# A change to a kernel

A Trainium2 kernel in Tile. Each change is traced through the code before it is run; then its result is given, and at the end why.

## The inputs

From the reference program:

~~~python
D_MODEL = 1024
BATCH = 1
SEQ = 2048
DEPTH = 1
CTX_LEN = 256
GRID_W = 64
HEAD_SIZE = 64
N_HEADS_A = 16
WIDTH_A = N_HEADS_A * HEAD_SIZE
WIDTH_B = D_MODEL
CONV_K = 31
LORA_W = 64
LORA_A = 64
RWKV_COLS = 3 * WIDTH_A + 2 * LORA_W + 2 * LORA_A
IN_COLS = RWKV_COLS + WIDTH_A + 2 * WIDTH_B + WIDTH_B + 2 * D_MODEL
MOD_COLS = 3 * D_MODEL
NORM_EPS = 1e-6
LNX_EPS = 64e-5
LN_EPS = 1e-5
kernel_name = 'bidir_rwkv7_conformer_hybrid_dit'
_first_inputs = setup_inputs
_narrow_inputs = setup_inputs
~~~

The reference program's inputs, by name, type and shape:

~~~text
x: float32 [1, 2048, 1024]
c: float32 [1, 1024]
ctx: float32 [1, 256, 1024]
c_ctx: float32 [1024]
norm_w: float32 [1, 1024]
w_mod: float32 [1, 1024, 3072]
b_mod: float32 [1, 3072]
w_in: float32 [1, 1024, 9472]
mu_shift: float32 [1, 3328]
w0: float32 [1, 2, 1024]
w2: float32 [1, 2, 64, 1024]
a0: float32 [1, 2, 1024]
a2: float32 [1, 2, 64, 1024]
k_k: float32 [1, 1024]
k_a: float32 [1, 1024]
r_k: float32 [1, 16, 64]
lnx_w: float32 [1, 1024]
lnx_b: float32 [1, 1024]
conv_w: float32 [1, 31, 1024]
conv_b: float32 [1, 1024]
cln_w: float32 [1, 1024]
cln_b: float32 [1, 1024]
w_proj_a: float32 [1, 1024, 1024]
w_proj_b: float32 [1, 1024, 1024]
w_out: float32 [1, 1024, 1024]
final_norm_w: float32 [1024]
~~~

## The kernel

This version passes the check below. Parts that the changes do not touch are left out, as marked.

~~~python
import math
from contextlib import ExitStack
import concourse.bass as bass
import concourse.tile as tile
from concourse import mybir
from concourse._compat import with_exitstack
from concourse.masks import make_identity
F32 = mybir.dt.float32
F16 = mybir.dt.float16
I32 = mybir.dt.int32
AF = mybir.ActivationFunctionType
ALU = mybir.AluOpType
PSUM = bass.MemoryType.PSUM
DRAM = bass.MemoryType.DRAM
P = 128
NK = 8
D = 1024
TC = 256
TL = 2048
T = TC + TL
L = 64
# ... lines 22 to 25 left out
CONV_K = 31
HALO = CONV_K // 2
LNX_EPS = 64e-5
LN_EPS = 1e-5
NORM_EPS = 1e-6
SEGS = [(0, 256)] + [(TC + 512 * i, 512) for i in range(4)]
C_MU, C_W0, C_A0, C_KK, C_KA, C_RK, C_LW, C_LB, C_CB, C_CLW, C_CLB, C_NW, C_BM, C_CW = (
# ... lines 33 to 39 stand in the diff
FSI = (1, 2, 3, 4)
FEND = 0.82
NWB = 6
NGB = 2
@with_exitstack
def kernel_body(ctx, tc, x, xT, cc, pp, w_in, w_mod, w_lora, w_pa, w_pb, w_out, fnw, bmg, out):
    nc = tc.nc
    V, S, G, PE = nc.vector, nc.scalar, nc.gpsimd, nc.tensor
    def pool(stk, name, bufs, side="left", psum=False):
        kw = dict(space=PSUM) if psum else dict(side=side)
        return stk.enter_context(tc.tile_pool(name=name, bufs=bufs, reuse_waits="tile", **kw))
    cp = ctx.enter_context(tc.tile_pool(name="cp", bufs=1))
    dr = ctx.enter_context(tc.tile_pool(name="dr", bufs=1, space=DRAM))
    bkD = [dr.tile([P, 2, NCH, 2, L], F32, name=f"bkD{p}") for p in range(NPAIR)]
    arD = [dr.tile([P, 2, NCH, 2, L], F32, name=f"arD{p}") for p in range(NPAIR)]
    vD = [dr.tile([P, 2, T], F32, name=f"vD{p}") for p in range(NPAIR)]
    boD = [dr.tile([P, TL], F32, name=f"boD{p}") for p in range(NPAIR)]
    gaD = [dr.tile([P, TL], F32, name=f"gaD{p}") for p in range(NPAIR)]
    maD = [dr.tile([P, TL], F32, name=f"maD{p}") for p in range(NPAIR)]
    yaD = [dr.tile([P, TL], F32, name=f"yaD{p}") for p in range(NPAIR)]
    mbD = [dr.tile([P, TL], F32, name=f"mbD{p}") for p in range(NPAIR)]
    zcD = [dr.tile([P, TL], F32, name=f"zcD{p}") for p in range(NPAIR)]
    gbD = [dr.tile([P, TL], F32, name=f"gbD{p}") for p in range(NPAIR)]
    mgD = [dr.tile([P, TL], F32, name=f"mgD{p}") for p in range(NPAIR)]
# ... lines 64 to 69 stand in the diff
    make_identity(nc, ident)
    ones = cp.tile([P, P], F32, name="ones")
    G.memset(ones, 1.0)
    bones = cp.tile([P, P], F32, name="bones")
# ... lines 74 to 79 stand in the diff
        for hh in range(2):
            for tt in range(2):
                m = msk[hh * 64:hh * 64 + 64, d, tt * 64:tt * 64 + 64]
                incl = (d == 0 and tt == 1)
                G.affine_select(out=m, in_=m, compare_op=ALU.is_ge, fill=0.0,
                                base=0 if incl else -1, pattern=[[1, 64]], channel_multiplier=-1)
    par = cp.tile([P, NPP], F32, name="par")
    nc.sync.dma_start(par, pp)
    hpar = cp.tile([P, 58], F32, name="hpar")
    V.tensor_scalar(hpar, par[:, 0:58], 0.5, None, op0=ALU.mult)
    omu = cp.tile([P, 26], F32, name="omu")
    V.tensor_scalar(omu, par[:, C_MU:C_MU + 26], -1.0, 1.0, op0=ALU.mult, op1=ALU.add)
    hka = cp.tile([P, 8], F32, name="hka")
    V.tensor_scalar(hka, par[:, C_KA:C_KA + 8], 0.5, None, op0=ALU.mult)
    oka = cp.tile([P, 8], F32, name="oka")
    V.tensor_scalar(oka, hka, -1.0, 1.0, op0=ALU.mult, op1=ALU.add)
    hkk = cp.tile([P, 8], F32, name="hkk")
    V.tensor_scalar(hkk, par[:, C_KK:C_KK + 8], 0.5, None, op0=ALU.mult)
    hcl = cp.tile([P, 16], F32, name="hcl")
    V.tensor_scalar(hcl, par[:, C_CLW:C_CLW + 16], 0.5, None, op0=ALU.mult)
    eps = cp.tile([P, 3], F32, name="eps")
    G.memset(eps[:, 0:1], NORM_EPS)
    G.memset(eps[:, 1:2], LN_EPS)
    G.memset(eps[:, 2:3], LNX_EPS)
    mk32 = cp.tile([P, 1, 32], F32, name="mk32")
    V.tensor_copy(mk32[0:32, 0, :], msk[0:32, 0, 0:32])
    V.tensor_copy(mk32[32:64, 0, :], msk[32:64, 0, 32:64])
    V.tensor_copy(mk32[64:96, 0, :], msk[64:96, 0, 0:32])
    V.tensor_copy(mk32[96:128, 0, :], msk[96:128, 0, 32:64])
    PL = cp.tile([P, NPAIR, 2, NCH], F32, name="PL")
    mod = cp.tile([P, 16, 2], F32, name="mod")
# ... lines 111 to 122 left out
    def pow2(pool, src, n):
        f = pool.tile([P, n], F32, name="p2f", bufs=2)
        V.tensor_scalar(f, src, 1e-30, 1e30, op0=ALU.max, op1=ALU.min)
        t = pool.tile([P, n], I32, name="p2t", bufs=2)
        V.tensor_scalar(t, f.bitcast(I32), 1, None, op0=ALU.logical_shift_right)
        V.tensor_scalar(t, t, 0x1FC00000, None, op0=ALU.add)
        V.tensor_scalar(t, t, 0x7F800000, None, op0=ALU.bitwise_and)
        t2 = pool.tile([P, n], I32, name="p2x", bufs=2)
        V.tensor_scalar(t2, t, 0x7F800000, None, op0=ALU.bitwise_xor)
        sc = pool.tile([P, 2 * n], F32, name="p2s", bufs=8)
        V.tensor_scalar(sc[:, 0:n], t2.bitcast(F32), 2.0 ** 13, None, op0=ALU.mult)
        V.tensor_scalar(sc[:, n:2 * n], t.bitcast(F32), 2.0 ** -14, None, op0=ALU.mult)
        return sc
    def load_w1(src, wp, wbufs):
        wf = wp.tile([P, NK, P], F32, name="wf", bufs=1)
        nc.sync.dma_start(wf, src)
        ss = wp.tile([P, 1], F32, name="wss", bufs=2)
        if wp is wp1:
            jk = wp.tile([P, NK, P], F16, name="wjk", bufs=1)
        else:
            jk = fp.tile([P, NK, P], F16, name="wjk", tag="f5", bufs=4)
        S.activation(jk, wf, AF.Square, accum_out=ss)
        return wf, wbufs, ss
    def load_w2(st, wp, pspool, tag):
        wf, wbufs, ss = st
        gt = "g" if wp is wp1 and wbufs == NGB else ""
        hi = wp.tile([P, NK, P], F16, name="whi", tag="whi" + gt, bufs=wbufs)
        lo = wp.tile([P, NK, P], F16, name="wlo", tag="wlo" + gt, bufs=wbufs)
        pf = pspool.tile([P, 512], F32, name="pf2", tag=tag)
        PE.matmul(pf[:, 0:1], ones, ss, start=True, stop=True)
        sc = pow2(wp, pf[:, 0:1], 1)
        S.activation(hi, wf, AF.Copy, scale=sc[:, 0:1])
        V.scalar_tensor_tensor(lo, wf, sc[:, 0:1], hi, op0=ALU.mult, op1=ALU.subtract)
        return hi, lo, sc[:, 1:2]
    def load_w(src, wp, pspool, tag, wbufs):
        return load_w2(load_w1(src, wp, wbufs), wp, pspool, tag)
    def mm3(ps, whi, wlo, xhi, xlo):
        for k in range(NK):
            PE.matmul(ps, whi[:, k, :], xhi(k), start=(k == 0), stop=False)
            PE.matmul(ps, whi[:, k, :], xlo(k), start=False, stop=False)
            PE.matmul(ps, wlo[:, k, :], xhi(k), start=False, stop=(k == NK - 1))
    sh_ = ctx.enter_context(ExitStack())
    hp = pool(sh_, "hp", 1)
    hH = hp.tile([P, NK, TL], F16, name="hH")
    hL = hp.tile([P, NK, TL], F16, name="hL")
# ... lines 168 to 173 stand in the diff
    hLc = hc.tile([P, NK, TC], F16, name="hLc")
    wp1 = pool(s1, "wp1", 1)
    p1 = pool(s1, "p1", 1)
    psg = pool(s1, "psg", 3, psum=True)
    psk = pool(s1, "psk", 1, psum=True)
    s0 = ctx.enter_context(ExitStack())
# ... lines 180 to 183 left out
    S.activation(ct0, cs, AF.Tanh, scale=0.5)
    V.scalar_tensor_tensor(ct0, ct0, 1.0, cs, op0=ALU.add, op1=ALU.mult)
    V.tensor_scalar(cs, ct0, 0.5, None, op0=ALU.mult)
# ... lines 187 to 192 left out
    def stats(si):
        t0, w = SEGS[si]
        pq = ps0.tile([P, 512], F32, name="pq")
        for k in range(NK):
            sq = p0.tile([P, 512], F32, name="sq", tag="sx", bufs=3)
            S.activation(sq[:, :w], xts[si][:, k, :w], AF.Square)
            PE.matmul(pq[:, :w], ones, sq[:, :w], start=(k == 0), stop=(k == NK - 1))
        rs = p0.tile([P, 512], F32, name="rs")
        S.activation(rs[:, :w], pq[:, :w], AF.Ln, scale=1.0 / D, bias=eps[:, 0:1])
        S.activation(rs[:, :w], rs[:, :w], AF.Exp, scale=-0.5)
        rss[si] = rs
    def make_h(si):
        t0, w = SEGS[si]
        j = 1 if si == 0 else 0
        xt, rs = xts.pop(si), rss.pop(si)
        dh = hHc if si == 0 else hH[:, :, t0 - TC:t0 - TC + w]
        dl = hLc if si == 0 else hL[:, :, t0 - TC:t0 - TC + w]
        for k in range(NK):
            xs = p0.tile([P, 512], F32, name="xs", tag="sx", bufs=3)
# ... lines 212 to 216 left out
    for nb in range(4):
        pm = ps0.tile([2, 512], F32, name="pm", tag="pq")
# ... lines 219 to 237 left out
    S.activation(hb, modA, AF.Square, scale=46.0, accum_out=hs_[:, 0:1])
# ... lines 239 to 253 left out
    def gate_row():
        for nb in range(2):
            pm = ps0.tile([2, 512], F32, name="pm", tag="pq")
# ... lines 257 to 265 left out
    def gemm(wt, t0, w, pool, tag):
        ps = pool.tile([P, 512], F32, name="pg", tag=tag)
# ... lines 268 to 280 left out
    def unscale(wt, f, pool, bufs=8):
# ... lines 282 to 294 left out
    def load_cols(cts):
        ws = []
        for ct in cts:
            wt = load_w(w_in[ct], wp1, psk, "k", NWB)
# ... lines 299 to 301 left out
    def project(ws, raws, si):
        t0, w = SEGS[si]
        raw = p1.tile([P, 3, 512], F32, name="raw", tag="raw", bufs=2)
        for a, (wt, un, ct) in enumerate(ws):
            pg = gemm(wt, t0, w, psg, "pg")
            S.activation(raw[:, a, :w], pg, AF.Copy, scale=un)
        ed = p1.tile([P, 3, 64], F32, name="ed", bufs=1)
        if 1 <= si <= 3:
            G.tensor_copy(ed[:, :len(ws), :], raw[:, :len(ws), w - 64:w])
        raws[si] = (raw, ed)
    def mix(ws, raws, si):
# ... lines 313 to 315 left out
        Ms = []
        for a, (wt, un, ct) in enumerate(ws):
# ... lines 318 to 341 left out
        for a, (wt, un, ct) in enumerate(ws):
            V.scalar_tensor_tensor(Ms[a][:, :w], sh[:, a, :w], par[:, C_MU + ct:C_MU + ct + 1], Ms[a][:, :w], op0=ALU.mult, op1=ALU.add)
        return Ms
    def use_lora(si, Ms):
# ... lines 346 to 348 left out
        ss = p0.tile([P, 1], F32, name="lss", bufs=2)
        S.activation(lx[:, 0, 0, :w], Ms[1][:, :w], AF.Square, accum_out=ss)
        pf = psk.tile([P, 512], F32, name="pfl", tag="k")
        PE.matmul(pf[:, 0:1], ones, ss, start=True, stop=True)
        sc = pow2(p0, pf[:, 0:1], 1)
# ... lines 354 to 365 left out
    def invert(Asb, A21, stores):
# ... lines 367 to 371 left out
        tmp = pt.tile([P, 256], F32, name="tmp", bufs=1)
        for j in range(31):
            n, r = j + 1, 31 - j
            tv = tmp[:, 0:n * r].rearrange("p (s t) -> p s t", t=r)
            V.tensor_tensor(tv, AU[:, j:j + 1, j + 1:].broadcast_to([P, n, r]), X[:, 0:n, j:j + 1].broadcast_to([P, n, r]), op=ALU.mult)
            V.tensor_tensor(X[:, 0:n, j + 1:], X[:, 0:n, j + 1:], tv, op=ALU.add)
# ... lines 378 to 380 left out
        later.append(lambda: invert2(Asb, A21, DF, stores))
    def invert2(Asb, A21, DF, stores):
        for half in range(2):
            us = slice(16 * half, 16 * half + 16)
            pf = psF.tile([P, 16, 32], F32, name="pf")
            for u in range(16):
                for h in range(2):
                    b0, b1 = h * 64, h * 64 + 32
                    PE.matmul(pf[b1:b1 + 32, u, :], A21[b0:b0 + 32, 16 * half + u, :], DF[b0:b0 + 32, 16 * half + u, :], start=True, stop=True)
            for h in range(2):
                b1 = h * 64 + 32
                S.activation(DF[b1:b1 + 32, us, :], pf[b1:b1 + 32], AF.Copy)
            pf = psF.tile([P, 16, 32], F32, name="pf")
            for u in range(16):
                for h in range(2):
                    b0, b1 = h * 64, h * 64 + 32
                    PE.matmul(pf[b0:b0 + 32, u, :], DF[b1:b1 + 32, 16 * half + u, :], Asb[b1:b1 + 32, 16 * half + u, :], start=True, stop=True)
            for h in range(2):
                b0 = h * 64
                S.activation(A21[b0:b0 + 32, us, :], pf[b0:b0 + 32], AF.Copy)
        for (p, d, c0, n, u0) in stores:
            nc.sync.dma_start(TA[p][:, d, c0:c0 + n, :], Asb[:, u0:u0 + n, :])
            for h in range(2):
                nc.sync.dma_start(TB[p][h, :, d, c0:c0 + n, :], A21[h * 64:h * 64 + 32, u0:u0 + n, :])
    def products(si, p, t0, w, kM, rM, kkh, w2a2, units, ubase):
# ... lines 406 to 412 stand in the diff
        ua = pt.tile([P, 1], F32, name="ua", bufs=2)
        V.tensor_tensor(ua, wsc, lsc[:, SEGS.index((t0, w)):SEGS.index((t0, w)) + 1], op=ALU.mult)
        def lora(ps, q):
            PE.matmul(ps, wlh[:, q, :], lt[:, q, :w], start=True, stop=False)
            PE.matmul(ps, wll[0:64, q, :], lt[0:64, q, :w], start=False, stop=True)
        Asb, A21 = units
        sgs, Eis, tas, kds, bks, ars = [], [], [], [], [], []
        for d in range(2):
# ... lines 421 to 424 left out
            S.activation(tw[:, :w], pw[:, :w], AF.Tanh, scale=uw, bias=hpar[:, C_W0 + ca:C_W0 + ca + 1])
            sg = tt()
            o = 0 if d == 0 else 1
            G.memset(sg[:, :n, (L if d == 0 else 0):(L + 1 if d == 0 else 1)], 0.0)
            V.tensor_scalar(sg[:, :n, o:o + L], c3(tw[:, :w]), 0.5, 0.5, op0=ALU.mult, op1=ALU.add)
            if d == 0:
                V.tensor_tensor_scan(f2(sg)[:, ::-1], f2(smk)[:, ::-1], f2(sg)[:, ::-1], 0.0, op0=ALU.mult, op1=ALU.add)
            else:
                V.tensor_tensor_scan(f2(sg), f2(smb), f2(sg), 0.0, op0=ALU.mult, op1=ALU.add)
            sgs.append(sg)
        for d in range(2):
# ... lines 436 to 439 left out
            S.activation(ta[:, :w], pa[:, :w], AF.Tanh, scale=ua, bias=hpar[:, C_A0 + ca:C_A0 + ca + 1])
            tas.append(ta)
# ... lines 442 to 446 left out
        for d in range(2):
# ... lines 448 to 451 left out
            if d == 0:
                c0 = t0 // L
                V.tensor_copy(PL[:, p, 0, c0:c0 + n], E[:, :n, 0])
                Eb, Ea, Er = E[:, :n, 1:L + 1], Ei[:, :n, 0:L], Ei[:, :n, 1:L + 1]
            else:
                c0 = 0 if t0 == 0 else 4 + (T - (t0 + w)) // L
                V.tensor_copy(PL[:, p, 1, c0:c0 + n][:, ::-1], E[:, :n, L])
                Eb, Ea, Er = E[:, :n, 0:L], Ei[:, :n, 1:L + 1], Ei[:, :n, 1:L + 1]
            bk = pt.tile([P, 8, 2, L], F32, name="bk")
            ar = pt.tile([P, 8, 2, L], F32, name="ar")
            if d == 0:
                o4 = lambda t_, i: t_[:, :n, i, :]
            else:
                o4 = lambda t_, i: t_[:, :n, i, :][:, ::-1, ::-1]
            V.scalar_tensor_tensor(o4(ar, 0), kk, -2.0, Ea, op0=ALU.mult, op1=ALU.mult)
            V.tensor_tensor(o4(bk, 0), c3(ta[:, :w]), Eb, op=ALU.mult)
# ... lines 468 to 475 left out
            for c in range(n):
                for h in range(2):
                    hs = slice(h * 64, h * 64 + 64)
                    PE.matmul(pA[h * 64:h * 64 + 32, c, :], bk[hs, c, 0, 0:32], ar[hs, c, 0, :], start=True, stop=True)
                    PE.matmul(pA[h * 64 + 32:h * 64 + 64, c, 0:32], bk[hs, c, 0, 32:64], ar[hs, c, 0, 32:64], start=True, stop=True)
            V.tensor_tensor(Asb[:, u0:u0 + n, :], pA[:, :n, 0:32], mk32[:, 0:1, :].broadcast_to([P, n, 32]), op=ALU.mult)
# ... lines 482 to 488 stand in the diff
                V.scalar_tensor_tensor(kd, rM, par[:, C_RK + p:C_RK + p + 1], kd, op0=ALU.mult, op1=ALU.mult)
                pb = psk.tile([P, 512], F32, name="pb", tag="k")
                PE.matmul(pb, bones, kd, start=True, stop=True)
                bo = t5()
                S.activation(bo, pb, AF.Copy)
# ... lines 494 to 496 left out
    def use_pair(p, si, Ms):
        t0, w = SEGS[si]
        if si == 0:
            wlf = t5().rearrange("p (q c) -> p q c", q=4)
            nc.sync.dma_start(wlf, w_lora[p])
            wlh = pt.tile([P, 4, P], F16, name="wlh", bufs=1)
            wll = pt.tile([P, 4, P], F16, name="wll", bufs=1)
            ss = pt.tile([P, 1], F32, name="wlss", bufs=1)
            S.activation(wlh, wlf, AF.Square, accum_out=ss)
            pf = psk.tile([P, 512], F32, name="pfw", tag="k")
            PE.matmul(pf[:, 0:1], ones, ss, start=True, stop=True)
            sc = pow2(pt, pf[:, 0:1], 1)
            S.activation(wlh, wlf, AF.Copy, scale=sc[:, 0:1])
            V.scalar_tensor_tensor(wll, wlf, sc[:, 0:1], wlh, op0=ALU.mult, op1=ALU.subtract)
            uw = pt.tile([P, 2], F32, name="uw", bufs=1)
            V.tensor_scalar(uw[:, 0:1], sc[:, 1:2], 2.0 ** -14, None, op0=ALU.mult)
# ... lines 513 to 519 stand in the diff
            fillpe(2)
        pk = psk.tile([P, 512], F32, name="pk", tag="k")
        PE.matmul(pk[:, :w], bones, sq[:, :w], start=True, stop=True)
        V.tensor_scalar(ri[:, :w], pk[:, :w], 1e-24, None, op0=ALU.max)
        S.activation(ri[:, :w], ri[:, :w], AF.Ln)
        S.activation(ri[:, :w], ri[:, :w], AF.Exp, scale=-0.5)
        kkh = sq
        V.scalar_tensor_tensor(kkh[:, :w], kM[:, :w], hkk[:, p:p + 1], ri[:, :w], op0=ALU.mult, op1=ALU.mult)
        nc.sync.dma_start(vD[p][:, 0, t0:t0 + w], vM[:, :w])
        vr = t5()
        S.activation(vr[:, 0:w][:, ::-1], vM[:, :w], AF.Copy)
        r0 = 0 if t0 == 0 else TC + (T - (t0 + w))
        nc.sync.dma_start(vD[p][:, 1, r0:r0 + w], vr[:, :w])
        if si == 0:
            un = new_units()
            products(si, p, t0, w, kM, rM, kkh, w2a2, un, (0, 4))
# ... lines 536 to 554 left out
        products(si, p, t0, w, kM, rM, kkh, w2a2, cur["u"], (0, 24) if si % 2 == 1 else (8, 16))
# ... lines 556 to 558 left out
    gdst = dict(ga=(26, gaD), ma=(58, maD), gb=(50, gbD), mb=(66, mbD))
    def gate_unit(nm, ct, wt, un, i, psp, tag, tile, nsub=1):
        dst = gdst[nm][1]
        pg = psp.tile([P, 512], F32, name="pg", tag=tag)
        yield from gemm_parts(wt, TC + 512 * i, pg, nsub)
        tg = tile()
        S.activation(tg, pg, AF.Tanh, scale=un)
        if nm[0] == "g":
            gs = tile()
            S.activation(gs, pg, AF.Copy, scale=un)
            V.scalar_tensor_tensor(tg, tg, 1.0, gs, op0=ALU.add, op1=ALU.mult)
# ... lines 570 to 576 stand in the diff
        for n, (nm, ct) in enumerate(early):
            wt = nxt or load_w(w_in[gdst[nm][0] + ct], wp1, psk, "k", NGB)
            un = unscale(wt, 0.5, wp1)
            nxt = None
            for i in range(4):
                for _ in gate_unit(nm, ct, wt, un, i, psg, "pg", t5):
                    pass
                if i == 1 and n + 1 < len(early):
                    nm2, ct2 = early[n + 1]
                    nxt = load_w(w_in[gdst[nm2][0] + ct2], wp1, psk, "k", NGB)
                yield
    pfill = early_gen()
    tail = []
    def fillpe(n=1):
        for _ in range(n):
# ... lines 592 to 598 stand in the diff
        ws, raws = ws_next, {}
        for si in range(5):
            if j == 0:
                if si >= 2:
                    load_x(si)
                    stats(si)
                if si == 4:
                    load_gate(4)
# ... lines 607 to 613 stand in the diff
                f, r_, w_, i_ = pend.pop(0)
                f(i_, mix(w_, r_, i_))
# ... lines 616 to 622 stand in the diff
        if j == 0:
            for f, r_, w_, i_ in pend:
                f(i_, mix(w_, r_, i_))
            pend = []
            gate_row()
            s0.close()
# ... lines 629 to 632 left out
    tail.append(1)
    while later:
        fillpe(2)
        later.pop(0)()
    for f, r_, w_, i_ in pend:
        f(i_, mix(w_, r_, i_))
        while later:
            fillpe(3)
            later.pop(0)()
    for _ in pfill:
        pass
    s1.close()
    NSTEP = NPAIR * 9
    sf = ctx.enter_context(ExitStack())
    pG = pool(ctx, "pG", 2, psum=True)
    sb = ctx.enter_context(ExitStack())
    b1 = pool(sb, "b1", 1, "right")
# ... lines 650 to 655 stand in the diff
    NTT = 3
    Tt = [b1.tile([P, 2, 2, 4, 2, 32], F32, name=f"Tt{i}") for i in range(NTT)]
    for t in Tt:
        G.memset(t, 0.0)
    Sb = [[b1.tile([P, P], F32, name=f"Sb{d}{i}") for i in range(2)] for d in range(2)]
    for d in range(2):
        for i in range(2):
            G.memset(Sb[d][i], 0.0)
    st = {}
    def prep(g):
        p, s = divmod(g, 9)
        ks = slice(4 * s, 4 * s + 4)
        bk = bp.tile([P, 2, 4, P], F32, name="bk")
        nc.sync.dma_start(bk, bkD[p][:, :, ks].rearrange("p d c i l -> p d c (i l)"))
        ar = bp.tile([P, 2, 4, P], F32, name="ar")
# ... lines 671 to 676 stand in the diff
        for h in range(2):
            o = 64 * h
            nc.sync.dma_start(t[o:o + 32, h, :, :, 0, :], ta5[0, :, h, :, ks, :])
            nc.sync.dma_start(t[o + 32:o + 64, h, :, :, 1, :], ta5[1, :, h, :, ks, :])
            nc.sync.dma_start(t[o:o + 32, h, :, :, 1, :], tb5[:, h, :, ks, :])
        sc = bp.tile([P, 2, 4, 2, P], F32, name="sc")
        BK = bp.tile([P, 2, 4, P], F32, name="BK")
        UV = bp.tile([P, 2, 4, P], F32, name="UV")
        G.memset(UV[0:64], 0.0)
        yield
        for d in range(2):
            pb = pC.tile([P, 4, P], F32, name="pbk", tag="pC")
            for c in range(4):
                PE.transpose(pb[:, c, :], bk[:, d, c, :], ident)
            S.activation(BK[:, d], pb, AF.Copy)
# ... lines 692 to 708 stand in the diff
    def readout(p, i):
        y = ys.pop(i)
        sl = slice(512 * i, 512 * (i + 1))
        bo = bp.tile([P, 512], F32, name="bo", bufs=1)
        nc.sync.dma_start(bo, boD[p][:, sl])
        vn = bp.tile([P, 512], F32, name="vn", bufs=1)
# ... lines 715 to 723 stand in the diff
        PE.matmul(pv, bones, sq, start=True, stop=True)
        S.activation(sq, pv, AF.Ln, scale=1.0 / 64, bias=eps[:, 2:3])
        S.activation(sq, sq, AF.Exp, scale=-0.5)
        V.tensor_tensor(y, y, sq, op=ALU.mult)
        S.activation(y, y, AF.Identity, scale=par[:, C_LW + p:C_LW + p + 1], bias=par[:, C_LB + p:C_LB + p + 1])
        V.tensor_tensor(bo, bo, vn, op=ALU.mult)
        V.tensor_tensor(y, y, bo, op=ALU.add)
        V.tensor_tensor(y, y, ga, op=ALU.mult)
        nc.sync.dma_start(yaD[p][:, sl], y)
    H2 = [slice(0, 64), slice(64, 128)]
    def chunk(p, k, e, t):
        c = k % 4
        ar, sc, BK, UV = e["ar"], e["sc"], e["BK"], e["UV"]
        px, xs, psy = [None] * 2, [None] * 2, [None] * 2
        for d in range(2):
            px[d] = pX.tile([P, 192], F32, name="px")
            for hs in H2:
                PE.matmul(px[d][hs, 0:64], ar[:, d, c, 0:64], Sb[d][k % 2][:, hs], start=True, stop=True)
            for h, hs in enumerate(H2):
                PE.matmul(px[d][hs, 0:64], sc[:, d, c, h, 0:64], UV[:, d, c, hs], start=False, stop=True, skip_group_check=True)
# ... lines 744 to 756 stand in the diff
            for d in range(2):
                for hs in H2:
                    PE.matmul(psy[d][hs, 0:64], BK[:, d, c, hs], UV[:, d, c, hs], start=True, stop=True)
                pre = bp.tile([P, P], F32, name="pre", bufs=4)
                pl = PL[:, p, d, k + 1:k + 2]
                G.tensor_scalar(pre, Sb[d][k % 2], pl, 1.0, op0=ALU.mult, op1=ALU.mult)
                for hs in H2:
                    V.scalar_tensor_tensor(Sb[d][(k + 1) % 2][hs, hs], psy[d][hs, 0:64], pl[hs], pre[hs, hs], op0=ALU.mult, op1=ALU.add)
        tick()
        if k >= 4:
            for d in range(2):
                py = psy[d][:, 64:128]
                for hs in H2:
                    PE.matmul(py[hs, :], Sb[d][k % 2][:, hs], ar[:, d, c, 64:128], start=True, stop=True)
                for h, hs in enumerate(H2):
                    PE.matmul(py[hs, :], UV[:, d, c, hs], sc[:, d, c, h, 64:128], start=False, stop=True, skip_group_check=True)
                cl = k - 4 if d == 0 else 35 - k
                i, cc_ = divmod(cl, 8)
                if k < 20:
                    if i not in ys:
                        ys[i] = bp.tile([P, 512], F32, name="y", tag="y", bufs=6)
                    S.activation(ys[i][:, cc_ * 64:cc_ * 64 + 64], py if d == 0 else py[:, ::-1], AF.Copy)
                else:
                    yd = ys[i][:, cc_ * 64:cc_ * 64 + 64]
                    V.tensor_tensor(yd, py if d == 0 else py[:, ::-1], yd, op=ALU.add)
    def f5():
# ... lines 783 to 789 stand in the diff
                yield
# ... lines 791 to 800 stand in the diff
            pg = pG.tile([P, 512], F32, name="pg", tag="pG")
            yield from gemm_parts(wg, TC + 512 * i, pg, NSUB)
            tg = f5()
            S.activation(tg, pg, AF.Tanh, scale=ung)
            yield
            pu = pG.tile([P, 512], F32, name="pg", tag="pG")
            yield from gemm_parts(wu, TC + 512 * i, pu, NSUB)
            V.scalar_tensor_tensor(z[:, HALO + 512 * i:HALO + 512 * (i + 1)], tg, 1.0, pu, op0=ALU.add, op1=ALU.mult)
# ... lines 809 to 820 stand in the diff
        w2 = [load_w2(w1.pop(), wp2, pG, "pG")]
        w1.append(load_w1(tl[1][2], wp2, WB2))
        wu = None
        for n, (nm, ct, src) in enumerate(tl):
            wt = w2.pop(0)
            def ahead():
                if w1:
                    w2.append(load_w2(w1.pop(), wp2, pG, "pG"))
                if n + 2 < len(tl):
                    w1.append(load_w1(tl[n + 2][2], wp2, WB2))
            if nm == "wu":
                wu = wt
# ... lines 833 to 838 stand in the diff
            else:
                u = (y for i in range(4) for y in unit4(nm, ct, wt, un, i))
            for m, _ in enumerate(u):
                if m == 3:
                    ahead()
                yield
    def unit4(nm, ct, wt, un, i):
# ... lines 846 to 873 stand in the diff
            S.activation(tmp(), src(k), AF.Square, accum_out=ss[:, k:k + 1])
            if k % 2 == 1:
                yield
        s1_ = cw_.tile([P, 1], F32, name="s1_")
        V.tensor_reduce(s1_, ss, axis=mybir.AxisListType.X, op=ALU.add)
        pf = psp.tile([P, 512], F32, name="pfs", tag=tag)
        PE.matmul(pf[:, 0:1], ones, s1_, start=True, stop=True)
        sc = pow2(cw_, pf[:, 0:1], 1)
        hi = xpool.tile([P, NK, 512], F16, name="xhi", tag="xhi", bufs=nb)
        lo = xpool.tile([P, NK, 512], F16, name="xlo", tag="xlo", bufs=nb)
        for k in range(NK):
            S.activation(hi[:, k, :], src(k), AF.Copy, scale=sc[:, 0:1])
            V.scalar_tensor_tensor(lo[:, k, :], src(k), sc[:, 0:1], hi[:, k, :], op0=ALU.mult, op1=ALU.subtract)
            if k % 2 == 1:
                yield
        return hi, lo, sc[:, 1:2]
    def proj(w, ct, x3, cw_, psp, tag):
        ps = psp.tile([P, 512], F32, name="pp", tag=tag)
        mm3(ps, w[0][:, ct], w[1][:, ct], lambda k: x3[0][:, k, :], lambda k: x3[1][:, k, :])
# ... lines 893 to 905 stand in the diff
            if k % 3 == 1:
                yield
        pm = pG.tile([P, 512], F32, name="pmu", tag="pG")
        PE.matmul(pm, ones, mu, start=True, stop=True)
        S.activation(mu, pm, AF.Copy, scale=1.0 / D)
        qs = q1.tile([P, 512], F32, name="qsz", bufs=1)
        for k in range(NK):
            V.tensor_tensor(zc[:, k, :], zc[:, k, :], mu, op=ALU.subtract)
            if k == 0:
                S.activation(qs, zc[:, k, :], AF.Square)
            else:
                sq = tmp()
                S.activation(sq, zc[:, k, :], AF.Square)
                V.tensor_tensor(qs, qs, sq, op=ALU.add)
            if k % 2 == 1:
# ... lines 921 to 927 stand in the diff
            z = zc[:, k, :]
            V.tensor_tensor(z, z, rs, op=ALU.mult)
            th = tmp()
            S.activation(th, z, AF.Tanh, scale=hcl[:, k:k + 1], bias=hcl[:, 8 + k:9 + k])
            V.tensor_scalar(z, z, hcl[:, k:k + 1], hcl[:, 8 + k:9 + k], op0=ALU.mult, op1=ALU.add)
            gb = tmp()
            nc.sync.dma_start(gb, gbD[k][:, sl])
# ... lines 935 to 942 stand in the diff
            q1 = pool(stk, "q1", 2)
# ... lines 944 to 963 stand in the diff
                    ps, un = proj(wb, ct, x3, cw_, pG, "pG")
                    V.scalar_tensor_tensor(mb, ps, un, mb, op0=ALU.mult, op1=ALU.mult)
                    nc.sync.dma_start(mgD[ct][:, 512 * i:512 * (i + 1)], mb)
                    for _ in range(3):
                        next(nrm, None)
# ... lines 969 to 983 stand in the diff
        yield from mix_split(ORDER[0])
        for ct in range(NK):
            mix_proj(ORDER[0], ct)
            yield
        yield from mix_split(ORDER[1])
        c_["first"] = True
    def mix_split(i):
        ya = c_["a0"].tile([P, NK, 512], F32, name="ya")
# ... lines 992 to 994 left out
        c_["ya"] = yield from split(c_["a0"], c_["cw"], pG, "pG", lambda k: ya[:, k, :], c_["tmp"], 1)
    def mix_proj(i, ct):
        sl = slice(512 * i, 512 * (i + 1))
        if ct == 0:
            c_["mg"] = c_["a0"].tile([P, NK, 512], F32, name="mg")
        ma = c_["tmp"]()
        nc.sync.dma_start(ma, maD[ct][:, sl])
        mb = c_["tmp"]()
        nc.sync.dma_start(mb, mgD[ct][:, sl])
# ... lines 1004 to 1013 stand in the diff
    def tick():
        cnt["n"] += 1
        if prv[0] is not None:
            next(prv[0], None)
        want = min(cnt["n"] * NF // NEND, NF)
        while cnt["done"] < want:
            next(fill, None)
            cnt["done"] += 1
    cb = None
    for _ in prep(0):
        pass
    for g in range(NSTEP):
# ... lines 1026 to 1030 left out
        e = st.pop(g)
        for c in range(4):
# ... lines 1033 to 1035 left out
            if cnt["n"] >= NEND and cb is None:
                for _ in fill:
                    pass
                sf.close()
                sh_.close()
                cb = conv_branch()
            if cb is not None:
                next(cb, None)
# ... lines 1044 to 1059 left out
    a0, cw_, tmp = c_["a0"], c_["cw"], c_["tmp"]
# ... lines 1061 to 1065 left out
    def out_weights(nb):
# ... lines 1067 to 1069 left out
        H = c1.tile([P, NK, 512], F16, name=f"woH{nb}")
        Lo = c1.tile([P, NK, 512], F16, name=f"woL{nb}")
        ss = cw_.tile([P, 1], F32, name="wss")
        yield
        S.activation(H, wof, AF.Square, accum_out=ss)
        yield
        pf = psc.tile([P, 512], F32, name="pfo", tag="pp")
        PE.matmul(pf[:, 0:1], ones, ss, start=True, stop=True)
        sc = c1.tile([P, 2], F32, name=f"wosc{nb}")
# ... lines 1079 to 1084 left out
    def out_rows(i, m3):
        for tt_ in range(4):
# ... lines 1087 to 1091 left out
            for nh in range(2):
                hs = slice(nh * 512, nh * 512 + 512)
                H, Lo, sc = wo[nh]
# ... lines 1095 to 1153 left out
        "w_in": tiles(i["w_in"], 74),
        "w_mod": np.asarray(i["w_mod"]).reshape(8, 128, 6, 512).transpose(2, 1, 0, 3),
        "w_lora": lora,
        "w_pa": tiles(i["w_proj_a"], 8),
        "w_pb": tiles(i["w_proj_b"], 8),
# ... lines 1159 to 1162 left out
def kernel(**inputs):
# ... lines 1164 to 1169 left out
    for name in _INS:
        a = np.ascontiguousarray(lay[name])
        arrays[f"in_{name}_dram"] = a
        args.append(nc.dram_tensor(f"in_{name}_dram", a.shape, mybir.dt.from_np(a.dtype), kind="ExternalInput").ap())
    args.append(nc.dram_tensor("out_0_dram", (TL, D), F32, kind="ExternalOutput").ap())
# ... lines 1175 to 1178 left out
~~~

## The check

Each version is built for the chip and then run in the instruction-level simulator with its race detector on. The run must end, and the outputs must be finite and agree with the reference within bounds. A version can fail by a data race, a semaphore race, a deadlock, NaN or inf, wrong values, a read of memory that it has not written, or a refusal by the build. The simulator fills memory that was never written with NaN and refuses most reads of bytes that still belong to an earlier tile. Tile gives a tile its slot at its first write; tiles of one tag take their slots in the order in which the code first writes them, while other ready work may be reordered; a deadlock over slots is found when the kernel is built. The race detector takes semaphore waits and drains, with what follows from them, as order. Queue order serves between TensorE's matmuls and transposes, except in the row-tile case below; on another engine it does not order a compute instruction's write after an earlier compute instruction's read, whatever the distance. It also counts as data races, when nothing orders them, two engines on one PSUM bank and 32-partition quadrant, reads included; two matmuls from different row tiles of one tiling mode into one bank and quadrant; and two Pool instructions in which different Q7 cores both read or both write the same 16 partitions, the cores being counted from each operand's start partition. A wait on an engine's compute instruction covers its earlier compute instructions. Most reads of SBUF or PSUM bytes last written under another tensor's name are refused, padding included.

## Change 1, to the kernel above

~~~diff
--- before.py
+++ after.py
@@ -33,7 +33,8 @@
     0, 26, 42, 58, 66, 74, 82, 90, 98, 106, 114, 122, 130, 154)
 NPP = 154 + 31 * 8
 NEARLY = 20
-NCV = 2
+NCV = 3
+GF = 6
 NCF = 3
 WB2 = 3
 NSUB = 4
@@ -64,6 +65,7 @@
     TA = [dr.tile([P, 2, NCH, 32], F32, name=f"TA{p}") for p in range(NPAIR)]
     TB = [dr.tile([2, 32, 2, NCH, 32], F32, name=f"TB{p}") for p in range(NPAIR)]
     cuD = [[dr.tile([P, 32, 32], F32, name=f"cu{a}{b}") for b in range(2)] for a in range(2)]
+    wpD = [[dr.tile([P, NK, D], F16, name=f"wp{m}{j}") for j in range(2)] for m in range(2)]
     grD = dr.tile([D], F32, name="grD")
     loD = dr.tile([P, 4, T], F16, name="loD")
     ident = cp.tile([P, P], F32, name="ident")
@@ -74,6 +76,8 @@
     G.memset(bones, 0.0)
     G.memset(bones[0:64, 0:64], 1.0)
     G.memset(bones[64:128, 64:128], 1.0)
+    cen = cp.tile([P, P], F32, name="cen")
+    V.scalar_tensor_tensor(cen, bones, -1.0 / 64, ident, op0=ALU.mult, op1=ALU.add)
     msk = cp.tile([P, 2, P], F32, name="msk")
     G.memset(msk, 1.0)
     for d in range(2):
@@ -168,6 +172,7 @@
     cs = cp.tile([P, NK, 2], F32, name="cs")
     hsc = cp.tile([P, 2], F32, name="hsc")
     lsc = cp.tile([P, 5], F32, name="lsc")
+    wpU = [cp.tile([P, NK], F32, name=f"wpU{m}") for m in range(2)]
     s1 = ctx.enter_context(ExitStack())
     hc = pool(s1, "hc", 1, "right")
     hHc = hc.tile([P, NK, TC], F16, name="hHc")
@@ -406,7 +411,7 @@
         n = w // L
         c3 = lambda ap: ap.rearrange("p (c l) -> p c l", l=L)
         f2 = lambda ap: ap[:, :n, :].rearrange("p c l -> p (c l)")
-        kv, rv_, kk = c3(kM[:, :w]), c3(rM[:, :w]), c3(kkh[:, :w])
+        kv, kk = c3(kM[:, :w]), c3(kkh[:, :w])
         lt = pt.tile([P, 4, 512], F16, name="lt", bufs=1)
         nc.sync.dma_start(lt[:, :, :w], loD[:, :, t0:t0 + w])
         wlh, wll, uw, wsc = w2a2
@@ -482,7 +487,10 @@
             for h in range(2):
                 S.activation(A21[h * 64:h * 64 + 32, u0:u0 + n, :], pA[h * 64:h * 64 + 32, :n, 32:64], AF.Copy)
             V.tensor_tensor(o4(bk, 1), c3(kd[:, :w]), Eb, op=ALU.mult)
-            V.tensor_tensor(o4(ar, 1), rv_, Er, op=ALU.mult)
+            if si == 0:
+                G.memset(ar[:, :n, 1, :], 0.0)
+            else:
+                V.tensor_tensor(o4(ar, 1), c3(rM[:, :w]), Er, op=ALU.mult)
             nc.sync.dma_start(bkD[p][:, d, c0:c0 + n], bk[:, :n])
             nc.sync.dma_start(arD[p][:, d, c0:c0 + n], ar[:, :n])
             if d == 0 and t0 > 0:
@@ -513,7 +521,7 @@
             V.tensor_copy(uw[:, 1:2], sc[:, 1:2])
             cur["w"] = (wlh, wll, uw[:, 0:1], uw[:, 1:2])
         w2a2 = cur["w"]
-        kM, rM, vM = Ms
+        kM, vM, rM = Ms if si > 0 else Ms + [None]
         sq, ri = t5(), t5()
         S.activation(sq[:, :w], kM[:, :w], AF.Square, scale=par[:, C_KK + p:C_KK + p + 1])
         if tail:
@@ -570,7 +578,7 @@
         else:
             V.tensor_scalar(tg, tg, 0.5, 0.5, op0=ALU.mult, op1=ALU.add)
         nc.sync.dma_start(dst[ct][:, 512 * i:512 * (i + 1)], tg)
-    gates = [(nm, ct) for ct in range(NK) for nm in ("ga", "ma", "gb", "mb")]
+    gates = [(nm, ct) for nm in ("ga", "gb", "mb", "ma") for ct in range(NK)]
     early, gates = gates[:NEARLY], gates[NEARLY:]
     def early_gen():
         nxt = None
@@ -592,7 +600,7 @@
             next(pfill, None)
     jobs = [((24, 25), use_lora)]
     for p in range(NPAIR):
-        jobs.append(((8 + p, p, 16 + p), lambda si, Ms, p=p: use_pair(p, si, Ms)))
+        jobs.append(((8 + p, 16 + p, p), lambda si, Ms, p=p: use_pair(p, si, Ms)))
     ws_next = load_cols(jobs[0][0])
     pend = []
     for j, (cts, use) in enumerate(jobs):
@@ -607,7 +615,7 @@
                 make_h(si)
                 if si == 4:
                     load_gate(5)
-            project(ws, raws, si)
+            project(ws[:2] if si == 0 else ws, raws, si)
             while later:
                 later.pop(0)()
             while pend:
@@ -616,7 +624,7 @@
             if si == 2 and j + 1 < len(jobs):
                 ws_next = load_cols(jobs[j + 1][0])
             if si == 0:
-                pend.append((use, raws, ws, 0))
+                pend.append((use, raws, ws[:2], 0))
             elif si >= 2:
                 pend.append((use, raws, ws, si - 1))
         pend.append((use, raws, ws, 4))
@@ -650,6 +658,8 @@
     bp = pool(sb, "bp", 2, "right")
     wp2 = pool(sf, "wp2", 1)
     fp = pool(sf, "fp", 2)
+    zps = ctx.enter_context(ExitStack())
+    zp = pool(zps, "zp", 2, "right")
     pX = pool(sb, "pX", 2, psum=True)
     pS = pool(sb, "pS", 2, psum=True)
     pC = pool(sb, "pC", 2, psum=True)
@@ -671,6 +681,7 @@
         nc.sync.dma_start(ar, arD[p][:, :, ks].rearrange("p d c i l -> p d c (i l)"))
         vv = bp.tile([P, 2, 256], F32, name="vv")
         nc.sync.dma_start(vv, vD[p][:, :, 256 * s:256 * s + 256])
+        nq = 64 if s == 0 else P
         t = Tt[g % NTT]
         ta5 = TA[p].rearrange("(h q s) d k t -> q s h d k t", h=2, q=2)
         tb5 = TB[p].rearrange("h s d k t -> s h d k t")
@@ -692,17 +703,17 @@
             yield
             pv = pC.tile([P, 4, P], F32, name="pvt", tag="pC")
             for c in range(4):
-                PE.matmul(pv[64:128, c, :], vv[:, d, c * 64:c * 64 + 64], ident, start=True, stop=True)
+                PE.matmul(pv[64:128, c, :], vv[:, d, c * 64:c * 64 + 64], cen, start=True, stop=True)
             S.activation(UV[64:128, d], pv[64:128], AF.Copy)
             yield
             ps = [pC.tile([P, 4, P], F32, name="psc", tag="pC") for _ in range(2)]
             for c in range(4):
                 for h in range(2):
-                    PE.matmul(ps[h][:, c, :], bk[h * 64:h * 64 + 64, d, c, :], ar[h * 64:h * 64 + 64, d, c, :], start=True, stop=True)
+                    PE.matmul(ps[h][:, c, :nq], bk[h * 64:h * 64 + 64, d, c, :], ar[h * 64:h * 64 + 64, d, c, :nq], start=True, stop=True)
                 if c == 1:
                     yield
             for h in range(2):
-                V.tensor_tensor(sc[:, d, :, h, :], ps[h], msk[:, d:d + 1, :].broadcast_to([P, 4, P]), op=ALU.mult)
+                V.tensor_tensor(sc[:, d, :, h, :nq], ps[h][:, :, :nq], msk[:, d:d + 1, :nq].broadcast_to([P, 4, nq]), op=ALU.mult)
             yield
         st[g] = dict(ar=ar, sc=sc, BK=BK, UV=UV)
     ys = {}
@@ -715,9 +726,6 @@
         nc.sync.dma_start(vn, vD[p][:, 0, TC + 512 * i:TC + 512 * (i + 1)])
         ga = bp.tile([P, 512], F32, name="ga", bufs=1)
         nc.sync.dma_start(ga, gaD[p][:, sl])
-        pm = pC.tile([P, 512], F32, name="pm", tag="pC")
-        PE.matmul(pm, bones, y, start=True, stop=True)
-        V.scalar_tensor_tensor(y, pm, -1.0 / 64, y, op0=ALU.mult, op1=ALU.add)
         sq = bp.tile([P, 512], F32, name="sqy", bufs=1)
         S.activation(sq, y, AF.Square)
         pv = pC.tile([P, 512], F32, name="pv", tag="pC")
@@ -744,13 +752,13 @@
         tick()
         for d in range(2):
             xs[d] = bp.tile([P, 64], F32, name="xs", bufs=4)
-            S.activation(xs[d], px[d][:, 0:64], AF.Copy)
+            V.tensor_copy(xs[d], px[d][:, 0:64])
         for d in range(2):
             for h in range(2):
                 PE.matmul(px[d][0:64, 64 + 64 * h:128 + 64 * h], t[:, h, d, c].rearrange("p b t -> p (b t)"), xs[d], start=True, stop=True)
         tick()
         for d in range(2):
-            V.tensor_copy(UV[0:64, d, c, :], px[d][0:64, 64:192])
+            S.activation(UV[0:64, d, c, :], px[d][0:64, 64:192], AF.Copy)
         for d in range(2):
             psy[d] = pS.tile([P, P], F32, name="psy")
         if k < NCH - 1:
@@ -783,7 +791,7 @@
         return fp.tile([P, 512], F32, name="f5", tag="f5", bufs=4)
     def conv_gen(ct, z, cw):
         for i in range(4):
-            acc = fp.tile([P, 512], F32, name="acc")
+            acc = zp.tile([P, 512], F32, name="acc")
             S.activation(acc, z[:, 512 * i:512 * i + 512], AF.Identity, scale=cw[:, 0:1], bias=par[:, C_CB + ct:C_CB + ct + 1])
             for k in range(1, CONV_K):
                 V.scalar_tensor_tensor(acc, z[:, k + 512 * i:k + 512 * i + 512], cw[:, k:k + 1], acc, op0=ALU.mult, op1=ALU.add)
@@ -791,10 +799,10 @@
             nc.sync.dma_start(zcD[ct][:, 512 * i:512 * i + 512], acc)
     def glu_tile(ct, wu, wg):
         unu = unscale(wu, 0.5, wp2)
-        cw = fp.tile([P, CONV_K], F32, name="cw")
+        cw = zp.tile([P, CONV_K], F32, name="cw")
         V.tensor_scalar(cw, par[:, C_CW + CONV_K * ct:C_CW + CONV_K * (ct + 1)], unu, None, op0=ALU.mult)
         ung = unscale(wg, 0.5, wp2)
-        z = fp.tile([P, TL + 2 * HALO], F32, name="z", bufs=2)
+        z = zp.tile([P, TL + 2 * HALO], F32, name="z", bufs=2)
         G.memset(z[:, 0:HALO], 0.0)
         G.memset(z[:, HALO + TL:], 0.0)
         for i in range(4):
@@ -809,12 +817,23 @@
             yield
         convs.append(conv_gen(ct, z, cw))
     convs = []
+    c_ = {}
+    zqs = ctx.enter_context(ExitStack())
     def tile_list():
+        prs = [("p" + "ba"[m], ct, (w_pb, w_pa)[m][ct]) for m in range(2) for ct in range(NK)]
+        gs = [(nm, c2, w_in[gdst[nm][0] + c2]) for nm, c2 in gates]
         for ct in range(NK):
             yield ("wu", ct, w_in[34 + ct])
             yield ("wg", ct, w_in[42 + ct])
-            for nm, c2 in gates[(ct * len(gates)) // NK:((ct + 1) * len(gates)) // NK]:
-                yield (nm, c2, w_in[gdst[nm][0] + c2])
+            for g_ in gs[(ct * GF) // NK:((ct + 1) * GF) // NK]:
+                yield g_
+            if ct >= 2 and prs:
+                yield prs.pop(0)
+        for g_ in gs[GF:]:
+            yield g_
+            if prs:
+                yield prs.pop(0)
+        yield from prs
     def fill_gen():
         tl = list(tile_list())
         w1 = [load_w1(tl[0][2], wp2, WB2)]
@@ -833,6 +852,14 @@
                 ahead()
                 yield
                 continue
+            if nm[0] == "p":
+                m = 0 if nm == "pb" else 1
+                for j in range(2):
+                    nc.sync.dma_start(wpD[m][j][:, ct, :], wt[j].rearrange("p k c -> p (k c)"))
+                V.tensor_copy(wpU[m][:, ct:ct + 1], wt[2])
+                ahead()
+                yield
+                continue
             un = unscale(wt, 0.5, wp2)
             if nm == "wg":
                 u = glu_tile(ct, wu, wt)
@@ -846,28 +873,34 @@
         yield from gate_unit(nm, ct, wt, un, i, pG, "pG", f5, NSUB)
         yield
     def filler():
+        nrm, ncv = None, 0
         for _ in fill_gen():
             for _ in range(NCV):
                 if convs and next(convs[0], 1) == 1:
                     convs.pop(0)
+                    ncv += 1
+            if ncv == NK:
+                if nrm is None:
+                    zps.close()
+                    c_["zq"] = pool(zqs, "zq", 1, "right")
+                    nrm = conv_norm(0, f5)
+                next(nrm, None)
             yield
         while convs:
             if next(convs[0], 1) == 1:
                 convs.pop(0)
-    def load_res(wpool, cw_, src, ct, w):
-        wf = cw_.tile([P, NK, P], F32, name="wf", tag="wf")
-        nc.sync.dma_start(wf, src[ct])
-        ss = cw_.tile([P, 1], F32, name="wss")
-        S.activation(w[0][:, ct], wf, AF.Square, accum_out=ss)
-        pf = pG.tile([P, 512], F32, name="pfw", tag="pG")
-        PE.matmul(pf[:, 0:1], ones, ss, start=True, stop=True)
-        sc = pow2(cw_, pf[:, 0:1], 1)
-        S.activation(w[0][:, ct], wf, AF.Copy, scale=sc[:, 0:1])
-        V.scalar_tensor_tensor(w[1][:, ct], wf, sc[:, 0:1], w[0][:, ct], op0=ALU.mult, op1=ALU.subtract)
-        V.tensor_copy(w[2][:, ct:ct + 1], sc[:, 1:2])
-    def res_tiles(wpool, nm):
-        return (wpool.tile([P, NK, NK, P], F16, name=f"wH{nm}"), wpool.tile([P, NK, NK, P], F16, name=f"wL{nm}"),
-                wpool.tile([P, NK], F32, name=f"wU{nm}"))
+        if nrm is None:
+            zps.close()
+            c_["zq"] = pool(zqs, "zq", 1, "right")
+            nrm = conv_norm(0, f5)
+        for _ in nrm:
+            pass
+    def load_res(wpool, nm, m):
+        w = (wpool.tile([P, NK, NK, P], F16, name=f"wH{nm}"), wpool.tile([P, NK, NK, P], F16, name=f"wL{nm}"), wpU[m])
+        for q in range(4):
+            for j in range(2):
+                nc.sync.dma_start(w[j][:, 2 * q:2 * q + 2].rearrange("p c k e -> p c (k e)"), wpD[m][j][:, 2 * q:2 * q + 2, :])
+        return w
     def split(xpool, cw_, psp, tag, src, tmp, nb=2):
         ss = cw_.tile([P, NK], F32, name="ss8")
         for k in range(NK):
@@ -893,13 +926,14 @@
         un = cw_.tile([P, 1], F32, name="unp", bufs=4)
         V.tensor_tensor(un, w[2][:, ct:ct + 1], x3[2], op=ALU.mult)
         return ps, un
-    def conv_norm(i, q1, tmp, cw_, res):
+    def conv_norm(i, tmp):
+        q1 = c_["zq"]
         sl = slice(512 * i, 512 * (i + 1))
         zc = q1.tile([P, NK, 512], F32, name="zc", bufs=1)
         for k in range(NK):
             nc.sync.dma_start(zc[:, k, :], zcD[k][:, sl])
         yield
-        mu = q1.tile([P, 512], F32, name="muz", bufs=1)
+        mu = q1.tile([P, 512], F32, name="muz", tag="muz", bufs=1)
         V.tensor_tensor(mu, zc[:, 0, :], zc[:, 1, :], op=ALU.add)
         for k in range(2, NK):
             V.tensor_tensor(mu, mu, zc[:, k, :], op=ALU.add)
@@ -921,7 +955,7 @@
                 yield
         pv = pG.tile([P, 512], F32, name="pva", tag="pG")
         PE.matmul(pv, ones, qs, start=True, stop=True)
-        rs = q1.tile([P, 512], F32, name="rsz", bufs=1)
+        rs = q1.tile([P, 512], F32, name="rsz", tag="muz", bufs=1)
         S.activation(rs, pv, AF.Ln, scale=1.0 / D, bias=eps[:, 1:2])
         S.activation(rs, rs, AF.Exp, scale=-0.5)
         for k in range(NK):
@@ -935,8 +969,7 @@
             V.scalar_tensor_tensor(z, th, 1.0, z, op0=ALU.add, op1=ALU.mult)
             V.tensor_tensor(z, z, gb, op=ALU.mult)
             yield
-        r = yield from split(q1, cw_, pG, "pG", lambda k: zc[:, k, :], tmp)
-        res.append(r)
+        c_["zc"] = zc
     def conv_branch():
         with ExitStack() as stk:
             q0 = pool(stk, "q0", 1)
@@ -944,20 +977,19 @@
             cw_ = pool(stk, "cw1", 2)
             def tmp():
                 return cw_.tile([P, 512], F32, name="tc5", tag="tc", bufs=6)
-            wb = res_tiles(q0, "b")
-            res = []
-            nrm = conv_norm(0, q1, tmp, cw_, res)
-            for ct in range(NK):
-                load_res(q0, cw_, w_pb, ct, wb)
-                next(nrm, None)
-                next(nrm, None)
-                yield
+            wb = load_res(q0, "b", 0)
+            def norm_split(i):
+                if i > 0:
+                    yield from conv_norm(i, tmp)
+                zc = c_["zc"]
+                c_["x3"] = yield from split(q1, cw_, pG, "pG", lambda k: zc[:, k, :], tmp)
+            nrm = norm_split(0)
             while next(nrm, 1) is None:
                 next(nrm, None)
                 yield
             for i in range(4):
-                x3 = res.pop(0)
-                nrm = conv_norm(i + 1, q1, tmp, cw_, res) if i < 3 else iter(())
+                x3 = c_["x3"]
+                nrm = norm_split(i + 1) if i < 3 else iter(())
                 for ct in range(NK):
                     mb = tmp()
                     nc.sync.dma_start(mb, mbD[ct][:, 512 * i:512 * (i + 1)])
@@ -969,15 +1001,12 @@
                     yield
                 for _ in nrm:
                     pass
+        zqs.close()
         a0 = pool(ctx, "a0", 1)
         cw_ = pool(ctx, "cw2", 2)
         def tmp():
             return cw_.tile([P, 512], F32, name="tc5", tag="tc", bufs=6)
-        wa = res_tiles(a0, "a")
-        for ct in range(NK):
-            load_res(a0, cw_, w_pa, ct, wa)
-            if ct % 2 == 1:
-                yield
+        wa = load_res(a0, "a", 1)
         c_.update(wa=wa, a0=a0, cw=cw_, tmp=tmp)
         while "ready" not in c_:
             yield
@@ -1004,10 +1033,9 @@
         ps, un = proj(c_["wa"], ct, c_["ya"], c_["cw"], pG, "pG")
         V.scalar_tensor_tensor(ma, ps, un, ma, op0=ALU.mult, op1=ALU.mult)
         V.tensor_tensor(c_["mg"][:, ct, :], mb, ma, op=ALU.add)
-    c_ = {}
     ORDER = (1, 2, 0, 3)
     fill = filler()
-    NF = (8 * NSUB + 1) * NK + 4 * NSUB * len(gates)
+    NF = (8 * NSUB + 1) * NK + 4 * NSUB * len(gates) + 2 * NK
     NEND = int(16 * NSTEP * FEND)
     cnt = dict(done=0, n=0)
     prv = [None]
~~~

### Trace

1. The diff, hunk by hunk:
 - `NCV` 2 to 3; `GF = 6`.
 - `wpD`: four DRAM tiles [P, 8, 1024] fp16.
 - `cen`: [P, P] in `cp`. `wpU`: two [P, 8] in `cp`.
 - `products`: the `ar` second half is zeroed when `si == 0`.
 - Job order is k, v, r; segment 0 projects only two of them.
 - `gates` goes by name instead of by `ct`.
 - New right-side pool `zp` takes `acc`, `cw`, `z`.
 - `prep`: width `nq` is 64 when `s == 0`; V is multiplied by `cen`.
 - `readout`: the mean block is removed.
 - `chunk`: two PSUM evacuations swap engines.
 - `tile_list`/`fill_gen` prepare `w_pb` and `w_pa`; `filler` starts `conv_norm(0, f5)` in pool `zq`.
 - `load_res` reads `wpD`; `conv_norm`, `conv_branch`, `c_` and `NF` are adjusted.

2. Segment 0 and the missing r. `project(ws[:2])` fills raw rows 0 and 1, k and v. Does something read row 2? The printed parts of `mix` loop over `ws`, which is `ws[:2]` in `pend`; the lora job already runs with two. `Ms + [None]` unpacks to k, v, None. `kM, vM, rM` matches (8+p, 16+p, p). In `products`, `rM` is read in the `else` arm (`si > 0`) and in the bonus arm (`t0 > 0`). Parts of `mix` are left out; no printed line needs row 2.

3. Is `arD` complete for segment 0? `G.memset(ar[:, :n, 1, :], 0.0)` writes half 1 and the V operation half 0, with n = 4, so the DMA of `ar[:, :n]` reads only written bytes. Both directions have c0 = 0, giving chunks 0 to 3, exactly step `s == 0`.

4. `nq = 64`: `sc[..., 64:128]` stays unwritten for s = 0. Chunks k = 0..3 read `sc[:, d, c, h, 0:64]` and `ar[..., 0:64]`. The readers of columns 64:128 stand under `if k >= 4`, which is s >= 1, where nq = 128. The mask product reads `ps[h][:, :, :64]`, all written by the eight matmuls. Closed.

5. Centring. `cen = ident - bones/64`, symmetric, block diagonal per head. The matmul gives v^T cen, so each head's value dimension has zero mean. S starts at zero, U is linear in S and V, and the update and readout act only on the key side; `pre` scales by `pl` per key row. Hence y has zero mean per head, which the removed subtraction produced. The bonus still reads uncentred `vD` as `vn`. `cen` is written after `ident` and `bones`, from two inputs starting at partition 0. Values agree up to fp32 rounding.

6. Engine swap. `V.tensor_copy(xs[d], px[d][:, 0:64])` is a PSUM read by VectorE; `S.activation(UV[0:64, d, c, :], px[d][0:64, 64:192])` reads 64 x 128 and writes the same count. Both are legal. Two engines on one PSUM bank could collide, which the Trainium skill's PSUM page calls a hardware error; these are accesses to one tile `px[d]`, which Tile orders per bank. The xs copy precedes the T matmul through data, and that matmul precedes the UV copy.

7. Gate order. Early 20 = ga 0..7, gb 0..7, mb 0..3; the remaining 12 are mb 4..7 and ma 0..7. `conv_norm(0)` reads `gbD[k]` inside `filler`: all gb were issued by `pfill`, drained before `s1.close()`. `gaD` is early too. `mbD` is read in `conv_branch` after fill is drained, and `maD` later.

8. Does `tile_list` count? gates per ct by `(ct*6)//8`: 0,1,1,1,0,1,1,1 = 6. prs for ct 2..7: 6; the tail has 6 gates with 6 prs, then 4. Total 16 wu/wg, 12 gates, 16 prs. Steps: 33*8 + 16*12 + 16 = 472, equal to `NF`.

9. Can `z` (bufs 2) deadlock, with glu(ct) written before conv(ct-2) is issued? A conv takes 4*30 yields plus an end, 121 nexts, about 41 steps at NCV = 3. glu0 takes steps 2-33; conv0 is appended at 34 and ends about 74; glu2 starts at 84. conv1 ends about 115, glu3 starts at 134. Tightest, ct 4 without a gate: conv3 is appended at 166, ends about 207; glu5 starts at 218. conv4 ends about 256, glu6 starts at 268. conv7 is appended at 350, ends about 391. No glu meets an unissued conv; `cw` follows the same rhythm.

10. `conv_norm(0, f5)` starts near step 391, after `ncv == 8`, so all `zcD` DMAs are issued. `zps.close()` removes `zp`, the top right-side pool, and `zq` takes its place. f5 slots: th and gb are used between two yields; `gate_unit` takes tg and gs after its gemm with no yield until done; no glu is alive to hold tg. pG has two slots: a gate's pg may be held while pmu is written and evacuated at once; pva comes four yields later. `ahead()` runs at m == 3, where unit 0 has finished its bank. No cycle.

11. The shared tag `muz`, bufs 1: is mu still needed when rs is written? Its last read is the k = 7 subtraction, before pv. The next norm's mu follows the last rs multiply. The next `zc` follows the previous `split`, in program order: `nrm` is drained before the next `norm_split` starts.

12. Weight staging. `wt[j]` [P, 8, 128] is flattened to 1024 into `wpD[m][j][:, ct, :]`; `load_res` reads two ct at a time for q = 0..3, covering 8. "pb" is m = 0, "pa" m = 1. Each column of `wpU` is written once, before `proj`. `ahead()` is called once per entry, so `w1` and `w2` stay in step; whi/wlo with 3 slots hold at most wu, wg and the next.

13. Space in bytes in the scan phase: hp 65536, wp2 about 17152, f5 8192, zp 20992, b1 14336, bp 76800, together 203008; the printed part of `cp` is about 7456 before the change. Against about 208 KiB that leaves about 2,400 for hidden `cp` tiles, and the change adds 576. The total cannot be formed from printed lines. zq is 16384 + 2048 + 2048 = 20480, below zp's 20992. The later phases lose `wf` and one rs buffer.

14. Pool order: right side is b1, bp, zp, then zq; `zqs.close()` runs before a0 opens on the left, while `sf` and `sh_` are left pools. `c_["x3"]` is taken before the next `norm_split` starts.

15. Weighing. The riskiest new access is `conv_norm(0)` reading `gbD` and `zcD` inside the filler; the new `gates` order and `ncv == NK` close it. The remaining doubts are the tight SBUF sum with hidden `cp` tiles and the hidden part of `mix`. The forecast is a pass.

Verdict before the run: it passes the check (chance of passing: 80 in 100).

### Result

The version passed the check.

## Why change 1 passed

A near version produced NaN or inf:

~~~text
NonfiniteError: gbD7_139 has 65536 nan elements, 100%
~~~

From that version to this one:

~~~diff
--- before.py
+++ after.py
@@ -579,5 +579,5 @@
             V.tensor_scalar(tg, tg, 0.5, 0.5, op0=ALU.mult, op1=ALU.add)
         nc.sync.dma_start(dst[ct][:, 512 * i:512 * (i + 1)], tg)
-    gates = [(nm, ct) for ct in range(NK) for nm in ("ga", "ma", "gb", "mb")]
+    gates = [(nm, ct) for nm in ("ga", "gb", "mb", "ma") for ct in range(NK)]
     early, gates = gates[:NEARLY], gates[NEARLY:]
     def early_gen():
~~~

`filler()` now starts `conv_norm(0, f5)` as soon as `ncv == NK`, while `fill_gen` still has entries left. `conv_norm` loads `gbD[k]` for all eight k, so every "gb" gate must have been issued by then. The new `gates` order secures it. The first 20 entries are ga 0 to 7, gb 0 to 7 and mb 0 to 3, and `for _ in pfill: pass` issues them before `s1.close()`. The twelve left are mb 4 to 7 and ma 0 to 7, which the filler's norm does not read.

In the near version the first 20 were all four names for ct 0 to 4. Its list left six entries after the ct loop: gb6, mb6, ga7, ma7, gb7, mb7. Counting filler steps, the eighth convolution ends near step 390, and the k = 7 load is the norm's 15th `next`, near step 404. gb6 had been done by about 382, but gb7 runs near 435 to 450. The load therefore came first in the program, and Tile had no earlier write to order it after. The message fits: `gbD7`, 65536 elements, 128 x 512, one slice, all NaN. The rule, a DRAM tile must be written earlier in the code than it is read, comes from the code and the check's NaN fill.

The trace in hindsight. Step 7 decided it, with step 10: all gb entries are early and drained before the norm in the filler begins. One remark is false: step 9 calls the case after ct 4 the tightest, with conv3 ending about 207 and glu5 starting at 218, but by its own counts conv0 ends about 74 and glu2 starts at 84, which leaves 10 steps against 11. No glu meets an unissued conv either way, so its conclusion holds. The counts recompute: 472 filler steps, 203008 bytes, 7456 bytes of printed `cp` tiles, about 2,400 left and 576 added. Step 2 rested on left-out lines of `mix`, and step 13 on hidden `cp` tiles; the pass settles both for the build and the simulator. Step 15 named the `gbD` read as the riskiest access, which the near version's run bears out. How the near version would behave on a chip was not run.

To carry over. When a consumer is moved ahead of the end of a work list, list which entries are already issued at its start and check that they cover every index it reads, the last one above all.
